# A change to a kernel

A Trainium2 kernel in Tile for eight cores. Each change is traced through the code before it is run; then its result is given, and at the end why.

## The inputs

From the reference program:

~~~python
D_MODEL = 1024
BATCH = 1
SEQ = 256
DEPTH = 1
DA_HEADS = 4
DA_HD = 64
DA_WIDTH = DA_HEADS * 2 * DA_HD
ML_HEADS = 4
ML_HD = 128
ML_WIDTH = ML_HEADS * ML_HD
CONV_W = 4
CHUNK = 64
Q_BLOCK = 128
N_GROUPS = 4
EXPERTS_PER_GROUP = 8
TOP_K = 2
D_EXPERT = 256
EPS = 1e-6
IN_SIZES = (DA_WIDTH, DA_WIDTH, DA_WIDTH,
            2 * ML_WIDTH, ML_WIDTH, ML_WIDTH,
            2 * ML_HEADS,
            D_MODEL, D_MODEL)
N_IN = sum(IN_SIZES)
kernel_name = 'hybrid_diffattn_mlstm_hmoe_adaln'
_drawn_inputs = setup_float32
def setup_float32(seed: int = 0) -> dict:
    key = jax.random.key(0)
    ks = jax.random.split(key, 32)
    L, D, G, E, F = DEPTH, D_MODEL, N_GROUPS, EXPERTS_PER_GROUP, D_EXPERT
    nrm = lambda k, shape, s: jax.random.normal(k, shape, jnp.float32) * s
    f_bias = jnp.broadcast_to(jnp.linspace(3.0, 6.0, ML_HEADS, dtype=jnp.float32), (L, ML_HEADS))
    b_if = jnp.concatenate([nrm(ks[5], (L, ML_HEADS), 0.1),
                            f_bias + nrm(ks[6], (L, ML_HEADS), 0.1)], axis=-1)
    return {
        'x': nrm(ks[0], (BATCH, SEQ, D), 1.0),
        'c': nrm(ks[1], (BATCH, D), 1.0),
        'w_ada': nrm(ks[2], (L, D, 6 * D), 0.5 * D ** -0.5),
        'b_ada': nrm(ks[3], (L, 6 * D), 0.01),
        'norm1': 1.0 + nrm(ks[4], (L, D), 0.02),
        'w_in': nrm(ks[7], (L, D, N_IN), D ** -0.5),
        'b_if': b_if,
        'conv_w': nrm(ks[8], (L, CONV_W, 2 * ML_WIDTH), CONV_W ** -0.5),
        'conv_b': nrm(ks[9], (L, 2 * ML_WIDTH), 0.01),
        'lam_q1': nrm(ks[10], (L, DA_HD), 0.1),
        'lam_k1': nrm(ks[11], (L, DA_HD), 0.1),
        'lam_q2': nrm(ks[12], (L, DA_HD), 0.1),
        'lam_k2': nrm(ks[13], (L, DA_HD), 0.1),
        'diff_norm': 1.0 + nrm(ks[14], (L, 2 * DA_HD), 0.02),
        'mlstm_norm': 1.0 + nrm(ks[15], (L, ML_HD), 0.02),
        'w_br_a': nrm(ks[16], (L, DA_WIDTH, D), DA_WIDTH ** -0.5),
        'w_br_m': nrm(ks[17], (L, ML_WIDTH, D), ML_WIDTH ** -0.5),
        'w_out': nrm(ks[18], (L, D, D), D ** -0.5),
        'norm2': 1.0 + nrm(ks[19], (L, D), 0.02),
        'w_rg': nrm(ks[20], (L, D, G), D ** -0.5),
        'b_rg': nrm(ks[21], (L, G), 0.01),
        'w_re': nrm(ks[22], (L, D, G * E), D ** -0.5),
        'b_re': nrm(ks[23], (L, G * E), 0.01),
        'w_e1': nrm(ks[24], (L, G, E, D, F), D ** -0.5),
        'w_e3': nrm(ks[25], (L, G, E, D, F), D ** -0.5),
        'w_e2': nrm(ks[26], (L, G, E, F, D), F ** -0.5),
        'norm_f': 1.0 + nrm(ks[27], (D,), 0.02),
    }
def setup_float32(seed=0):
    import zlib
    import numpy as np
    out = dict(_drawn_inputs(seed))
    spreads = {}
    factors = {'b_ada': 4.398,
     'norm1': 6.064,
     'conv_b': 64.0,
     'lam_q1': 8.0,
     'lam_q2': 4.417,
     'diff_norm': 8.0,
     'mlstm_norm': 8.0,
     'norm2': 4.487,
     'b_rg': 8.0,
     'b_re': 8.0,
     'norm_f': 9.676}
    for name, (base, spread) in spreads.items():
        noise = np.random.default_rng([zlib.crc32(name.encode()), seed]).standard_normal(out[name].shape)
        drawn = base * np.exp(spread * noise) if base else spread * noise
        out[name] = __import__('jax').numpy.asarray(drawn.astype(out[name].dtype))
    for name, factor in factors.items():
        out[name] = (out[name] * factor).astype(out[name].dtype)
    return out
def setup_inputs():
    return {k: jnp.asarray(v).astype(jnp.bfloat16) for k, v in setup_float32(0).items()}
~~~

## The kernel

This version passes the check below. Parts that the changes do not touch are left out, as marked.

~~~python
import numpy as np
import ml_dtypes
from concourse import mybir
import concourse.bass as bass
F32 = mybir.dt.float32
BF = mybir.dt.bfloat16
F16 = mybir.dt.float16
AF = mybir.ActivationFunctionType
ALU = mybir.AluOpType
AX = mybir.AxisListType
EPS = 1e-6
TAGS = {
    "w2": "A", "htf0": "B", "gt2b": "B", "htf1": "B1", "h2g": "B1", "x_sb": "C", "h2row": "K", "XT": "D", "wada1": "D",
    "eo": "E", "og_": "F", "w_g": "G", "ym": "G",  "fo": "I",
    "xo": "I", "hT": "K", "yr5": "C", "junk2": "L", "gd": "L", "gth": "N", "sl": "N", "xg": "K", "w_head": "E",
"t1": "qk", "t2": "W", "o2": "cvx", "h2b": "Pm", "h2": "U", "x2": "raw", "xa": "og", "xs2": "og2",
    "ktmp": "Pt", "dq": "cv", "dk": "th", "sc": "qk", "pr": "W", "A": "Pm", "At": "Pt", "p1": "U",
}
CAP = 64
ALLC = ("core_a", "core_b", "hbm")
GROUPS = [list(range(8))]
def input_shard_spec():
    return {
        "w_ada": (None, ALLC, None),
        "c": (None, ALLC),
        "w_e1": (None, None, ALLC, None, None),
        "w_e3": (None, None, ALLC, None, None),
        "w_e2": (None, None, ALLC, None, None),
    }
# ... lines 30 to 42 left out
def _static_tables():
    ident = np.eye(128)
    ones = np.ones((128, 128))
    t16 = np.tile(np.eye(16), (8, 1))
    tri = (np.arange(128)[:, None] < np.arange(128)[None, :]) * 1.0
    iota = np.tile(np.arange(1, 4 * CAP + 1), (128, 1))
    jbase = np.tile(np.tile(np.arange(4) * CAP + 1.0, 2), (128, 1))
    a = np.concatenate([ident, ones, t16], axis=1).astype(ml_dtypes.bfloat16)
    b = np.concatenate([tri, iota, jbase], axis=1).astype(ml_dtypes.bfloat16)
    return a, b
def kernel(tc, ins, outs):
    nc = tc.nc
    out = outs[0]
    V, S, P, T, SP = nc.vector, nc.scalar, nc.gpsimd, nc.tensor, nc.sync
    ET = mybir.EngineType
    tabs_t, small_t = (nc.inline_tensor(a, name=n) for a, n in zip(_core_tables(), ("tabs_t", "small_t")))
    ca_t, cb_t = (nc.inline_tensor(a, name=n) for a, n in zip(_static_tables(), ("ca_t", "cb_t")))
    def wait_for(ins_, prev):
        tc.add_manual_dep(ins_.ins, prev.ins.name, mybir.DependencyInfo(mybir.DependencyClass.Sync, mybir.DependencyReason.DATA), reason="pace")
    with tc.sbuf_pool(name="sb", bufs=1) as sb, tc.psum_pool(name="ps", bufs=8) as psp, tc.manual_schedule(engines={ET.PE, ET.Activation, ET.SP, ET.DVE}):
        def psum(dt=F32):
            return psp.tile([128, 512 if dt == F32 else 1024], dt, name="pst", tag="ps")
        def tl(shape, dt=F32, name=None):
            return sb.tile(list(shape), dt, name=name, tag=TAGS.get(name, name))
        def warm(n, cols=256):
            ps = psum()
            for _ in range(n):
                T.matmul(ps[:, 0:cols], lhsT=wz[:, 0:128], rhs=wz[:, 0:cols], start=True, stop=True)
        wz = tl([128, 256], BF, "wz")
        V.memset(wz[:], 0.0)
        c_sb = tl([128, 1], BF, "c_sb")
        SP.dma_start(out=c_sb[:], in_=ins["c"].rearrange("a b -> b a"))
        wada1 = tl([128, 2048], BF, "wada1")
        SP.dma_start(out=wada1[:], in_=ins["w_ada"][0][:, 0:2048])
        S.preload_act_table_set("natural_log_exp_and_others")
        ca = tl([128, 272], BF, "ca")
        SP.dma_start(out=ca[:], in_=ca_t[:])
        x_sb = tl([128, 2, 1024], BF, "x_sb")
        x2d = ins["x"][0]
        for t in range(2):
            SP.dma_start(out=x_sb[:, t, :], in_=x2d[t * 128:(t + 1) * 128, :])
        identb, onesb, t16b = ca[:, 0:128], ca[:, 128:256], ca[:, 256:272]
        prow = tl([64, 128], BF, "prow")
        SP.dma_start(out=prow[0:48, :], in_=ins["b_ada"][0].rearrange("(j f) -> j f", f=128))
        SP.dma_start(out=prow[48:56, :], in_=ins["norm1"][0].rearrange("(j f) -> j f", f=128))
        SP.dma_start(out=prow[56:64, :], in_=ins["norm2"][0].rearrange("(j f) -> j f", f=128))
        pid = nc.partition_id()
        hh = nc.s_assert_within(pid >> 1, 0, 3, skip_runtime_bounds_check_because="partition_id() is below 8, so half of it is below 4")
        ff = pid & 1
        w_in = ins["w_in"][0].rearrange("(k p) n -> p k n", p=128)
        w_if = tl([128, 8, 8], BF, "w_if")
        w_head = tl([128, 8, 512], BF, "w_head")
        paced = []
        def load(o, i, eng=SP, depth=3):
            d = eng.dma_start(out=o, in_=i)
            if len(paced) >= depth:
                wait_for(d, paced[-depth])
            paced.append(d)
            return d
        def load_head(i, k0=0, k1=8):
            load(w_head[:, k0:k1, i * 128:(i + 1) * 128], w_in[:, k0:k1, bass.ds(ff * 1536 + hh * 128 + i * 512, 128)])
        load_head(0, 0, 4)
        SP.dma_start(out=w_if[:], in_=w_in[:, :, 3584:3592])
        cw = ins["conv_w"][0]
        cbias = ins["conv_b"][0].rearrange("(a f) -> a f", f=512)
        crow = tl([16, 128], BF, "crow")
        for a in range(2):
            SP.dma_start(out=crow[4 * a:4 * a + 4, :], in_=cw[:, bass.ds(a * 512 + hh * 128, 128)])
        SP.dma_start(out=crow[8:10, :], in_=cbias[:, bass.ds(hh * 128, 128)])
        rowp = tl([1, 556], BF, "rowp")
        off = 0
        for n, w in (("diff_norm", 128), ("mlstm_norm", 128), ("lam_q1", 64), ("lam_q2", 64), ("lam_k1", 64), ("lam_k2", 64), ("b_rg", 4), ("b_re", 32), ("b_if", 8)):
            SP.dma_start(out=rowp[0:1, off:off + w], in_=ins[n][0:1, :])
            off += w
        smallc = tl([128, 2], F32, "smallc")
        SP.dma_start(out=smallc[:], in_=small_t[bass.ds(pid, 1), :, :].rearrange("a p f -> (a p) f"))
        epsb = tl([128, 2], F32, "epsb")
        V.memset(epsb[:, 0:1], EPS)
        V.memset(epsb[:, 1:2], -0.5)
        def rsqrt_act(o, ss, n, tmp):
            S.activation(tmp, ss, AF.Ln, bias=epsb[0:ss.shape[0], 0:1], scale=1.0 / n)
            S.activation(o, tmp, AF.Exp, scale=-0.5)
        sc_t = tl([128, 4], F32, "sc_t")
        S.activation(sc_t[:, 0:1], c_sb[:], AF.Exp, scale=-1.0)
        V.tensor_scalar(sc_t[:, 1:2], sc_t[:, 0:1], 1.0, None, op0=ALU.add)
        V.reciprocal(sc_t[:, 2:3], sc_t[:, 1:2])
        V.tensor_tensor(sc_t[:, 3:4], c_sb[:], sc_t[:, 2:3], op=ALU.mult)
        cs2 = tl([128, 2], BF, "cs2")
        V.tensor_copy(cs2[:, 0:1], sc_t[:, 3:4])
        V.tensor_tensor(cs2[:, 1:2], sc_t[:, 3:4], cs2[:, 0:1], op=ALU.subtract)
        cf = tl([128, 272], F32, "cf")
        V.tensor_copy(cf[:], ca[:])
        identf, onesf, t16f = cf[:, 0:128], cf[:, 128:256], cf[:, 256:272]
        def mod_part(w, nb, name):
            ncol = 16 * nb
            ps = psum()
            for j in range(ncol):
                T.matmul(ps[:, 2 * j:2 * j + 2], lhsT=w[:, j * 128:(j + 1) * 128], rhs=cs2[:], start=True, stop=True)
            part = tl([128, ncol], F32, name + "_part")
            V.tensor_reduce(part[:], ps[:, 0:2 * ncol].rearrange("p (j a) -> p j a", a=2), axis=AX.X, op=ALU.add)
            return part
        def mod_send(part, nb, name):
            ps2 = psum()
            row = tl([16, nb, 128], F32, name + "_row")
            for b in range(nb):
                T.transpose(ps2[0:16, b * 128:(b + 1) * 128], part[:, b * 16:(b + 1) * 16], identf)
            cp = V.tensor_copy(row[:].rearrange("p b f -> p (b f)"), ps2[0:16, 0:nb * 128])
            rec = tl([128, nb, 128], F32, name + "_rec")
            with tc.collective(replica_groups=GROUPS, shared_outs=[rec[:]], sems=1, stream=name) as cc:
                inc = cc.remote_dma_broadcast_einops(rec[:].rearrange("p b f -> p (b f)"), row[:].rearrange("p b f -> p (b f)"), remote_sem=cc.sems[0], repeat="R q f -> S (R q) f")
                cc.wait_inc(cc.sems[0], inc, acquire=[rec[:]])
            return rec, cp
        def mod_sum(rec, nb):
            ps = psum()
            for b in range(nb):
                T.matmul(ps[:, b * 16:(b + 1) * 16], lhsT=rec[:, b, :], rhs=t16f, start=True, stop=True)
            return ps
        warm(13)
        rec1, e1_src = mod_send(mod_part(wada1, 1, "e1"), 1, "e1")
        load_head(1, 0, 4)
        wait_for(paced[-1], e1_src)
        load_head(0, 4, 8)
        load_head(1, 4, 8)
        tabs = tl([128, 640], BF, "tabs")
        load_head(2)
        load(tabs[:], tabs_t[bass.ds(pid, 1), :, :].rearrange("a p f -> (a p) f"))
        load_head(3)
        alibi, caus, leb = tabs[:, 0:384], tabs[:, 384:512], tabs[:, 512:640]
        w_g = tl([128, 8, 256], BF, "w_g")
        for i, base in enumerate((3592, 4616)):
            load(w_g[:, :, i * 128:(i + 1) * 128], w_in[:, :, bass.ds(pid * 128 + base, 128)])
        wada2 = tl([128, 4096], BF, "wada2")
        for i in range(4):
            load(wada2[:, i * 1024:(i + 1) * 1024], ins["w_ada"][0][:, 2048 + i * 1024:3072 + i * 1024])
        gf = tl([16, 1024], BF, "gf")
        load(gf[:], ins["norm_f"].rearrange("(a f) -> a f", a=1).broadcast_to([16, 1024]))
        xo = tl([16, 2, 1024], BF, "xo")
        load(xo[:], x2d.rearrange("(t s) d -> s t d", t=2)[bass.ds(pid * 16, 16), :, :])
        cb = tl([128, 128 + 4 * CAP + 8], BF, "cb")
        load(cb[:], cb_t[:])
        trib, iotab, jbase = cb[:, 0:128], cb[:, 128:128 + 4 * CAP], cb[:, 128 + 4 * CAP:]
        w_br = tl([128, 8, 1024], BF, "w_br")
        for a, n in enumerate(("w_br_a", "w_br_m")):
            src = ins[n][0].rearrange("(k p) n -> p k n", p=128)
            for k in range(4):
                load(w_br[:, 4 * a + k, :], src[:, k, :])
        w_out = tl([128, 8, 1024], BF, "w_out")
        src = ins["w_out"][0].rearrange("(k p) n -> p k n", p=128)
        for k in range(8):
            load(w_out[:, k, :], src[:, k, :])
        w_r = tl([128, 8, 36], BF, "w_r")
        load(w_r[:, :, 0:4], ins["w_rg"][0].rearrange("(k p) n -> p k n", p=128))
        load(w_r[:, :, 4:36], ins["w_re"][0].rearrange("(k p) n -> p k n", p=128))
        w13 = tl([128, 4, 2, 8, 256], BF, "w13")
        def load_w13(j):
            for a, n in enumerate(("w_e1", "w_e3")):
                src = ins[n][0, j, 0].rearrange("(k p) f -> p k f", p=128)
                for k in range(2):
                    load(w13[:, j, a, 4 * k:4 * k + 4], src[:, 4 * k:4 * k + 4, :])
# ... lines 202 to 208 left out
            S.activation(junk[:, 0:512], x_sb[:, t, 0:512], AF.Square, accum_out=ssp4[:, 0, t:t + 1])
            V.scalar_tensor_tensor(junk2[:, 0:512], in0=x_sb[:, t, 512:1024], scalar=1.0, in1=x_sb[:, t, 512:1024], op0=ALU.mult, op1=ALU.mult, accum_out=ssp4[:, 1, t:t + 1])
        V.tensor_tensor(ss[:], ssp4[:, 0, :], ssp4[:, 1, :], op=ALU.add)
        rs = tl([128, 4], F32, "rs")
        rsqrt_act(rs[:, 0:2], ss[:], 1024, rs[:, 2:4])
        dg = tl([128, 2, 2, 128], BF, "dg")
        for t in range(2):
            V.tensor_scalar(dg[:, t, 0, :], identb, rs[:, t:t + 1], None, op0=ALU.mult)
        for t in range(2):
            V.scalar_tensor_tensor(dg[:, t, 1, :], in0=identb, scalar=rs[:, t:t + 1], in1=dg[:, t, 0, :], op0=ALU.mult, op1=ALU.subtract)
        psP = psum(BF)
        T.transpose(psP[:, 0:64], prow[0:64, :], identb[0:64, 0:64])
        pT = tl([128, 64], F32, "pT")
        V.tensor_copy(pT[:], psP[:, 0:64])
        cT = tl([128, 10], F32, "cT")
        hT = tl([128, 2, 8, 256], BF, "hT")
        htfs = [tl([128, 4, 256], F32, "htf%d" % i) for i in range(2)]
        def htf(k):
            return htfs[k // 4][:, k % 4, :]
        xps = []
        def x_t(k2):
            ps = psum()
            xps.append(ps)
            for kk in range(2):
                k = 2 * k2 + kk
                for t in range(2):
                    for a in range(2):
                        T.matmul(ps[:, kk * 256 + t * 128:kk * 256 + (t + 1) * 128], lhsT=x_sb[:, t, k * 128:(k + 1) * 128],
                                 rhs=dg[:, t, a, :], start=(a == 0), stop=(a == 1))
        x_t(0)
        x_t(1)
        m1 = mod_sum(rec1, 1)
        b1 = tl([128, 8], F32, "b1")
        s1 = tl([128, 8], F32, "s1")
        V.scalar_tensor_tensor(s1[:], in0=m1[:, 8:16], scalar=1.0, in1=pT[:, 8:16], op0=ALU.add, op1=ALU.add)
        V.tensor_tensor(b1[:], m1[:, 0:8], pT[:, 0:8], op=ALU.add)
        V.tensor_tensor(s1[:], s1[:], pT[:, 48:56], op=ALU.mult)
        x_t(2)
        x_t(3)
        T.transpose(psP[:, 64:74], crow[0:10, :], identb[0:10, 0:10])
        if_bank = psum()
        q_bank = psum()
        k_bank = psum()
        rb1 = psum()
        if_ps = [if_bank[:, 0:2], if_bank[:, 2:4]]
        rb2 = if_bank[:, 64:108]
        q_ps, k_ps = q_bank[:, 0:256], k_bank[:, 0:256]
        wif2 = [w_if[:, k, :][:, bass.ds(hh, 2, step=4)] for k in range(8)]
        def proj_a(k, a):
            st = dict(stop=(k == 7 and a == 1), skip_group_check=True)
            first = k == 0 and a == 0
            for t in range(2):
                T.matmul(if_ps[t], lhsT=hT[:, a, k, t * 128:(t + 1) * 128], rhs=wif2[k], start=(first and t == 0), **st)
            T.matmul(q_ps, lhsT=w_head[:, k, 0:128], rhs=hT[:, a, k, :], start=first, **st)
            T.matmul(k_ps, lhsT=w_head[:, k, 128:256], rhs=hT[:, a, k, :], start=first, **st)
        def h_lo(k):
            (P if k in (2, 5) else V).tensor_tensor(hT[:, 1, k, :], htf(k), hT[:, 0, k, :], op=ALU.subtract)
        for k in range(8):
            src = xps[k // 2][:, (k % 2) * 256:(k % 2) * 256 + 256]
            S.activation(htf(k), src, AF.Identity, bias=b1[:, k:k + 1], scale=s1[:, k:k + 1])
            V.tensor_copy(hT[:, 0, k, :], htf(k))
            if k > 0:
                h_lo(k - 1)
            proj_a(k, 0)
            if k > 1:
                proj_a(k - 2, 1)
            if k == 4:
                T.matmul(rb1[:, 0:512], lhsT=onesb[0:1, :], rhs=rowp[0:1, 0:512], start=True, stop=True)
                T.matmul(rb2, lhsT=onesb[0:1, :], rhs=rowp[0:1, 512:556], start=False, stop=True, skip_group_check=True)
        h_lo(7)
        rowb = tl([128, 556], F32, "rowb")
        S.copy(rowb[:, 0:512], rb1[:, 0:512])
        V.tensor_copy(rowb[:, 512:556], rb2)
        V.tensor_copy(cT[:], psP[:, 64:74])
        lef = tl([128, 128], F32, "lef")
        P.tensor_copy(lef[:], leb)
        lamp = tl([128, 2, 64], F32, "lamp")
        P.tensor_tensor(lamp[:].rearrange("p a e -> p (a e)"), rowb[:, 256:384], rowb[:, 384:512], op=ALU.mult)
        gain = tl([128, 3, 128], F32, "gain")
        for a in range(2):
            P.tensor_scalar(gain[:, 1 + a, :], rowb[:, a * 128:(a + 1) * 128], smallc[:, a:a + 1], None, op0=ALU.mult)
        P.tensor_tensor(gain[:, 0, :], gain[:, 1, :], gain[:, 2, :], op=ALU.add)
        proj_a(6, 1)
        proj_a(7, 1)
        def projR(w, t, c0, ncol, ps, k0=0, k1=8):
            for k in range(k0, k1):
                for a in range(2):
                    T.matmul(ps, lhsT=hT[:, a, k, t * 128:(t + 1) * 128], rhs=w[:, k, c0:c0 + ncol], start=(k == 0 and a == 0), stop=(k == 7 and a == 1))
        raw = tl([128, 2, 128], F32, "raw")
        yst = tl([128, 4, 2], F32, "yst")
        ysq = tl([128, 2, 128], F32, "ysq")
        y = tl([128, 2, 128], F32, "y")
        gth = tl([128, 2, 256], F16, "gth")
        v_sb = tl([128, 2, 128], F32, "v_sb")
        BLK = ((0, 0), (1, 0), (1, 1))
        def scores(ps, lq, rk, start=True):
            T.matmul(ps[:, 128:384], lhsT=lq[:, 128:256], rhs=rk[:, 0:256], start=start, stop=True, skip_group_check=True)
            T.matmul(ps[:, 0:128], lhsT=lq[:, 0:128], rhs=rk[:, 0:128], start=False, stop=True, skip_group_check=True)
        def transposed(mat, mt):
            tp = [psum(), psum()]
            for i in (1, 2):
                T.transpose(tp[1][:, i * 128:(i + 1) * 128], mat[:, i * 128:(i + 1) * 128], identf)
            T.transpose(tp[0][:, 0:128], mat[:, 0:128], identf)
            S.copy(mt[:, 128:384], tp[1][:, 128:384])
            V.tensor_copy(mt[:, 0:128], tp[0][:, 0:128])
        def weighted(mt):
            o = psum()
            T.matmul(o[:, 128:256], lhsT=mt[:, 128:256], rhs=v_sb[:, 0, :], start=True, stop=False)
            T.matmul(o[:, 128:256], lhsT=mt[:, 256:384], rhs=v_sb[:, 1, :], start=False, stop=True)
            T.matmul(o[:, 0:128], lhsT=mt[:, 0:128], rhs=v_sb[:, 0, :], start=True, stop=True)
            return o
        gbank = psum()
        T.matmul(gbank[:, 0:1], lhsT=wz[:, 0:128], rhs=wz[:, 0:1], start=True, stop=True)
        JS = ((1, slice(128, 384)), (0, slice(0, 128)))
        def gate(t, k0, k1):
            projR(w_g, t, 0, 256, gbank[:, t * 256:(t + 1) * 256], k0, k1)
        with tc.If(ff > 0) as cmp:
            ifv = tl([128, 2, 2], F32, "ifv")
            bif = rowb[:, 548:556][:, bass.ds(hh, 2, step=4)]
            V.tensor_tensor(ifv[:], if_bank[:, 0:4].rearrange("p (t a) -> p t a", t=2), bif.unsqueeze(1).broadcast_to([128, 2, 2]), op=ALU.add)
            lf = tl([128, 4, 2], F32, "lf")
            V.scalar_tensor_tensor(lf[:, 0, :], in0=ifv[:, :, 1], scalar=-1.0, in1=ifv[:, :, 1], op0=ALU.mult, op1=ALU.min)
            cv = tl([128, 2, 256], F32, "cv")
            V.tensor_scalar(cv[:, 0, :], q_ps, cT[:, 3:4], cT[:, 8:9], op0=ALU.mult, op1=ALU.add)
            S.activation(lf[:, 1, :], lf[:, 0, :], AF.Exp)
            S.activation(lf[:, 2, :], lf[:, 1, :], AF.Ln, bias=1.0)
            S.activation(cv[:, 1, :], k_ps, AF.Identity, bias=cT[:, 9:10], scale=cT[:, 7:8])
            S.preload_act_table_set("exp_and_others")
            def tap(a, j):
                sh = 3 - j
                V.scalar_tensor_tensor(cv[:, a, sh:256], in0=(q_ps, k_ps)[a][:, 0:256 - sh], scalar=cT[:, 4 * a + j:4 * a + j + 1], in1=cv[:, a, sh:256], op0=ALU.mult, op1=ALU.add)
            vo0, vo1 = psum()[:, 0:256], psum()[:, 0:256]
            projR(w_head, 0, 256, 256, vo0, 0, 4)
            V.scalar_tensor_tensor(lf[:, 3, :], in0=ifv[:, :, 1], scalar=0.0, in1=lf[:, 2, :], op0=ALU.min, op1=ALU.subtract)
            ub = psum()
            ups, bps = ub[:, 0:384], ub[:, 384:386]
            T.matmul(bps[:, 0:1], lhsT=lef[:], rhs=lf[:, 3, 0:1], start=True, stop=False, skip_group_check=True)
            T.matmul(bps[:, 1:2], lhsT=onesf, rhs=lf[:, 3, 0:1], start=False, stop=False, skip_group_check=True)
            T.matmul(bps[:, 1:2], lhsT=lef[:], rhs=lf[:, 3, 1:2], start=False, stop=True, skip_group_check=True)
            projR(w_head, 0, 256, 256, vo0, 4, 8)
            tap(0, 2)
            tap(0, 1)
            tap(0, 0)
            u = tl([128, 2], F32, "u")
            V.tensor_tensor(u[:], ifv[:, :, 0], bps[:, 0:2], op=ALU.subtract)
            Bm = tl([128, 2], F32, "Bm")
            V.tensor_copy(Bm[:], bps[:, 0:2])
            ubc = [u[:, t:t + 1].broadcast_to([128, 128]) for t in range(2)]
            T.matmul(ups[:, 0:128], lhsT=identb, rhs=caus, start=False, stop=False, skip_group_check=True)
            T.matmul(ups[:, 256:384], lhsT=identb, rhs=caus, start=False, stop=False, skip_group_check=True)
            for i, t in enumerate((0, 0, 1)):
                T.matmul(ups[:, i * 128:(i + 1) * 128], lhsT=ubc[t], rhs=identf, start=False, stop=(i == 2), skip_group_check=True)
            projR(w_head, 1, 256, 256, vo1, 0, 4)
            tap(1, 2)
            tap(1, 1)
            tap(1, 0)
            og = tl([128, 2, 128], F32, "og")
            S.copy(v_sb[:, 0, :], vo0[:, 0:128])
            S.activation(og[:, 0, :], vo0[:, 128:256], AF.Tanh, scale=0.5)
            th = tl([128, 2, 256], F32, "th")
            qk = tl([128, 2, 256], F32, "qk")
            for a in range(2):
                S.activation(th[:, a, :], cv[:, a, :], AF.Tanh, scale=0.5)
            mm = tl([128, 4, 2], F32, "mm")
            V.tensor_reduce(mm[:, 0, 1:2], ups[:, 128:384], axis=AX.X, op=ALU.max)
            V.tensor_reduce(mm[:, 0, 0:1], ups[:, 0:128], axis=AX.X, op=ALU.max)
            V.scalar_tensor_tensor(qk[:, 0, :], in0=th[:, 0, :], scalar=1.0, in1=cv[:, 0, :], op0=ALU.add, op1=ALU.mult)
            V.tensor_scalar(mm[:, 2, :], mm[:, 0, :], 0.0, -1.0, op0=ALU.max, op1=ALU.mult)
            V.scalar_tensor_tensor(qk[:, 1, :], in0=th[:, 1, :], scalar=1.0, in1=cv[:, 1, :], op0=ALU.add, op1=ALU.mult)
            qps = psum()
            scores(qps, qk[:, 0, :], qk[:, 1, :])
            projR(w_head, 1, 256, 256, vo1, 4, 8)
            W = tl([128, 384], F32, "W")
            for J, cs in JS:
                S.activation(W[:, cs], ups[:, cs], AF.Exp, bias=mm[:, 2, J:J + 1])
            S.copy(v_sb[:, 1, :], vo1[:, 0:128])
            S.activation(og[:, 1, :], vo1[:, 128:256], AF.Tanh, scale=0.5)
            V.tensor_tensor(mm[:, 3, :], mm[:, 2, :], Bm[:], op=ALU.subtract)
            emj = tl([128, 2], F32, "emj")
            S.activation(emj[:], mm[:, 3, :], AF.Exp)
            den = tl([128, 4, 2], F32, "den")
            Pm = tl([128, 384], F32, "Pm")
            for J, cs in JS:
                V.scalar_tensor_tensor(Pm[:, cs], in0=qps[:, cs], scalar=0.25 * 128 ** -0.5, in1=W[:, cs], op0=ALU.mult, op1=ALU.mult, accum_out=den[:, 0, J:J + 1])
            Pt = tl([128, 384], F32, "Pt")
            transposed(Pm, Pt)
            gate(0, 0, 2)
            V.scalar_tensor_tensor(den[:, 1, :], in0=den[:, 0, :], scalar=-1.0, in1=emj[:], op0=ALU.mult, op1=ALU.max)
            V.tensor_tensor(den[:, 2, :], den[:, 1, :], den[:, 0, :], op=ALU.max)
            V.reciprocal(den[:, 3, :], den[:, 2, :])
            og2 = tl([128, 2, 128], F32, "og2")
            P.tensor_scalar(og2[:], og[:], 0.5, 0.5, op0=ALU.mult, op1=ALU.add)
            ml_o = weighted(Pt)
            gate(0, 2, 8)
            gate(1, 0, 8)
            for J in (1, 0):
                V.scalar_tensor_tensor(raw[:, J, :], in0=ml_o[:, J * 128:(J + 1) * 128], scalar=den[:, 3, J:J + 1], in1=og2[:, J, :], op0=ALU.mult, op1=ALU.mult)
        with cmp.Else():
            dq = tl([128, 256], F32, "dq")
            S.activation(dq[:], q_ps[:, 0:256], AF.Copy, scale=0.125)
            S.preload_act_table_set("exp_and_others")
            dk = tl([128, 256], F32, "dk")
            V.tensor_copy(dk[:], k_ps[:, 0:256])
            lams = tl([128, 6], F32, "lams")
            V.tensor_reduce(lams[:, 0:2], lamp[:], axis=AX.X, op=ALU.add)
            S.activation(lams[:, 2:4], lams[:, 0:2], AF.Exp)
            V.tensor_tensor(lams[:, 4:5], lams[:, 3:4], lams[:, 2:3], op=ALU.subtract)
            V.tensor_scalar(lams[:, 5:6], lams[:, 4:5], -0.2, None, op0=ALU.add)
            vs = [psum()[:, 0:128], psum()[:, 0:128]]
            sps = [psum(), psum()]
            for c in range(2):
                T.matmul(sps[c][:, 0:384], lhsT=identb, rhs=alibi, start=True, stop=False, skip_group_check=True)
            projR(w_head, 0, 256, 128, vs[0], 0, 2)
            for c in range(2):
                scores(sps[c], dq[c * 64:(c + 1) * 64, :], dk[c * 64:(c + 1) * 64, :], start=False)
            projR(w_head, 0, 256, 128, vs[0], 2, 8)
            projR(w_head, 1, 256, 128, vs[1])
            gate(0, 0, 8)
            dm = tl([128, 2, 2], F32, "dm")
            pr = tl([128, 2, 384], F32, "pr")
            rsum = tl([128, 2, 2], F32, "rsum")
            rr = tl([128, 2, 2], F32, "rr")
            for c in range(2):
                for J, cs in JS:
                    V.tensor_reduce(dm[:, c, J:J + 1], sps[c][:, cs], axis=AX.X, op=ALU.max, negate=True)
                for J, cs in JS:
                    S.activation(pr[:, c, cs], sps[c][:, cs], AF.Exp, bias=dm[:, c, J:J + 1], accum_out=rsum[:, c, J:J + 1])
            V.tensor_scalar(rr[:, 0, :], rsum[:, 0, :], lams[:, 5:6], None, op0=ALU.mult)
            A = tl([128, 384], F32, "A")
            V.reciprocal(rr[:, 1, :], rsum[:, 1, :])
            V.tensor_tensor(rr[:, 1, :], rr[:, 0, :], rr[:, 1, :], op=ALU.mult)
            for J, cs in JS:
                V.scalar_tensor_tensor(A[:, cs], in0=pr[:, 1, cs], scalar=rr[:, 1, J:J + 1], in1=pr[:, 0, cs], op0=ALU.mult, op1=ALU.add)
            for t in range(2):
                S.copy(v_sb[:, t, :], vs[t])
            At = tl([128, 384], F32, "At")
            transposed(A, At)
            V.reciprocal(rr[:, 0, :], rsum[:, 0, :])
            gate(1, 0, 2)
            da_o = weighted(At)
            gate(1, 2, 8)
            for J in (1, 0):
                V.tensor_scalar(raw[:, J, :], da_o[:, J * 128:(J + 1) * 128], rr[:, 0, J:J + 1], None, op0=ALU.mult)
        S.activation(ysq[:, 0, :], raw[:, 0, :], AF.Square, scale=128 ** -0.5, accum_out=yst[:, 0, 0:1])
        V.scalar_tensor_tensor(ysq[:, 1, :], in0=raw[:, 1, :], scalar=1.0 / 128, in1=raw[:, 1, :], op0=ALU.mult, op1=ALU.mult, accum_out=yst[:, 0, 1:2])
        V.tensor_scalar(yst[:, 1, :], yst[:, 0, :], EPS, None, op0=ALU.add)
        P.tensor_tensor(yst[:, 2, :], yst[:, 1, :], epsb[:, 1:2].broadcast_to([128, 2]), op=ALU.pow)
        ymsg = tl([128, 2, 2, 128], BF, "ymsg")
        V.tensor_tensor(y[:], raw[:], gain[:, 0, :].unsqueeze(1).broadcast_to([128, 2, 128]), op=ALU.mult)
        S.activation(ymsg[:, 1, 0, :], y[:, 1, :], AF.Copy, scale=yst[:, 2, 1:2])
        S.activation(gth[:].rearrange("p t f -> p (t f)"), gbank[:, 0:512], AF.Tanh, scale=0.5)
        V.tensor_scalar(ymsg[:, 0, 0, :], y[:, 0, :], yst[:, 2, 0:1], None, op0=ALU.mult)
        for J in range(2):
            V.scalar_tensor_tensor(ymsg[:, J, 1, :], in0=y[:, J, :], scalar=yst[:, 2, J:J + 1], in1=ymsg[:, J, 0, :], op0=ALU.mult, op1=ALU.subtract)
        grec = tl([128, 512], F16, "grec")
        with tc.collective(replica_groups=GROUPS, shared_outs=[grec[:]], sems=1, stream="e2g") as cc:
            inc = cc.remote_dma_broadcast_einops(grec[:], gth[:].rearrange("p t f -> p (t f)"), remote_sem=cc.sems[0], rearrange="R (S q) f -> S (R q) f")
            cc.wait_inc(cc.sems[0], inc, acquire=[grec[:]])
        yrec = tl([128, 512], BF, "yrec")
        with tc.collective(replica_groups=GROUPS, shared_outs=[yrec[:]], sems=1, stream="e2y") as cc:
            inc = cc.remote_dma_broadcast_einops(yrec[:], ymsg[:].rearrange("p a b e -> p (a b e)"), remote_sem=cc.sems[0], rearrange="R (S q) f -> S (R q) f")
            cc.wait_inc(cc.sems[0], inc, acquire=[yrec[:]])
        part2 = mod_part(wada2, 2, "e1b")
        xop = psum(BF)
        for k in range(8):
            for hf in range(2):
                T.transpose(xop[:, k * 32 + hf * 16:k * 32 + hf * 16 + 16], xo[:, hf, k * 128:(k + 1) * 128], identb[0:16, 0:16])
        xoT = tl([128, 8, 32], F32, "xoT")
        S.copy(xoT[:].rearrange("p k s -> p (k s)"), xop[:, 0:256])
        S.preload_act_table_set("natural_log_exp_and_others")
        warm(8)
        yps = psum(BF)
        for ab in range(4):
            T.transpose(yps[:, ab * 128:(ab + 1) * 128], yrec[:, ab * 128:(ab + 1) * 128], identb)
        yT = tl([128, 2, 2, 4, 2, 16], BF, "yT")
        V.tensor_copy(yT[:].rearrange("p t b h a q -> p (t b h a q)"), yps[:, 0:512])
        yTv = yT[:].rearrange("p t b h a q -> p a h b t q")
        gpsT = psum(F16)
        idh = tl([128, 128], F16, "idh")
        P.tensor_copy(idh[:], identb)
        bp = [psum(), psum()]
        def branch(c, a):
            for d in range(4):
                for kt in range(4):
                    T.matmul(bp[c][:, (a * 4 + d) * 64:(a * 4 + d + 1) * 64], lhsT=w_br[:, a * 4 + kt, (4 * c + d) * 128:(4 * c + d + 1) * 128], rhs=yTv[:, a, kt], start=(kt == 0), stop=(kt == 3))
# ... lines 494 to 499 left out
        def gated(c):
            pv = bp[c][:].rearrange("p (x b s) -> p x b s", x=8, b=2)
            V.tensor_tensor(t1[:, c].rearrange("p a d s -> p (a d) s"), pv[:, :, 1, :], t2[:, c].rearrange("p a d s -> p (a d) s"), op=ALU.add)
            V.tensor_tensor(t1[:, c], t1[:, c], gT[:, :, 4 * c:4 * c + 4, :], op=ALU.mult)
            V.tensor_tensor(mg[:, c], t1[:, c, 0], t1[:, c, 1], op=ALU.add)
            V.tensor_copy(mT[:, 4 * c:4 * c + 4, 0:32], mg[:, c])
            V.tensor_tensor(mT[:, 4 * c:4 * c + 4, 32:64], mg[:, c], mT[:, 4 * c:4 * c + 4, 0:32], op=ALU.subtract)
# ... lines 507 to 518 left out
        gated(0)
        warm(3)
        ops = [psum(), psum()]
        def outp(c):
            for dt in range(8):
                for kt in range(4 * c, 4 * c + 4):
                    T.matmul(ops[c][:, dt * 64:(dt + 1) * 64], lhsT=w_out[:, kt, dt * 128:(dt + 1) * 128], rhs=mT[:, kt, :], start=(kt == 4 * c), stop=(kt == 4 * c + 3))
# ... lines 526 to 537 left out
        gd = tl([128, 8, 128], BF, "gd")
        P.tensor_tensor(gd[:], identb.unsqueeze(1).broadcast_to([128, 8, 128]), gt2[:].unsqueeze(2).broadcast_to([128, 8, 128]), op=ALU.mult)
        outp(1)
        x2 = tl([128, 8, 32], F32, "x2")
        o2 = tl([128, 2, 8, 2, 32], F32, "o2")
        def bc(t):
            return t[:].unsqueeze(2).broadcast_to([128, 8, 32])
# ... lines 545 to 554 left out
        V.tensor_reduce(sqr[:], sq[:].rearrange("p k s -> p s k"), axis=AX.X, op=ALU.add)
        warm(10)
        ssp = psum()
        T.matmul(ssp[:, 0:32], lhsT=onesf, rhs=sqr[:], start=True, stop=True)
# ... lines 559 to 567 left out
        h2row = tl([16, 2, 1024], BF, "h2row")
        def h2_rows(hf):
            for k in range(8):
                T.transpose(hps[hf][0:16, k * 128:(k + 1) * 128], h2b[:, 0, k, hf * 16:(hf + 1) * 16], identb)
        warm(9)
        lps = psum()
        for a in range(2):
            for hf in range(2):
                for k in range(8):
                    T.matmul(lps[0:16, hf * 36:hf * 36 + 36], lhsT=h2b[:, a, k, hf * 16:(hf + 1) * 16], rhs=w_r[:, k, :], start=(a == 0 and hf == 0 and k == 0), stop=(a == 1 and k == 7), skip_group_check=True)
        h2_rows(0)
        h2_rows(1)
        S.copy(h2row[:, 0, :], hps[0][0:16, :])
        L = tl([16, 72], F32, "L")
# ... lines 582 to 619 left out
        for j in range(4):
            src = ins["w_e2"][0, j, 0].rearrange("(k p) d -> p k d", p=128)
            for k in range(2):
                load(w2[:, j, k], src[:, k, :])
# ... lines 624 to 637 left out
        P.tensor_copy(x2b[:], x2[:])
        warm(26)
        gmine = gall[:].rearrange("p (x e) -> p x e", e=8)[:, :, bass.ds(pid, 1)].rearrange("p x o -> p (x o)")
        M4 = tl([128, 8], BF, "M4")
        V.tensor_scalar(M4[:], gmine, 0.0, None, op0=ALU.is_gt)
# ... lines 643 to 647 left out
        T.matmul(pps[:, 4:8], lhsT=trib, rhs=M4[:, 4:8], start=False, stop=True)
        warm(7)
        pos = tl([128, 4, 8], F32, "pos")
        V.scalar_tensor_tensor(pos[:, 0, :], in0=pps[:, 0:8], scalar=float(CAP), in1=M4[:], op0=ALU.is_lt, op1=ALU.mult)
# ... lines 652 to 655 left out
        NS = 4 * CAP
        Sm = tl([128, 2, NS], BF, "Sm")
        SG = tl([128, 2, NS], BF, "SG")
# ... lines 659 to 662 left out
        XT = tl([128, 8, NS], BF, "XT")
# ... lines 664 to 674 left out
        GT = tl([128, 2, 2, 128], BF, "GT")
        gtps = psum(BF)
        for pr_ in range(2):
            for t in range(2):
                T.transpose(gtps[:, (pr_ * 2 + t) * 128:(pr_ * 2 + t + 1) * 128], SG[:, t, pr_ * 128:(pr_ + 1) * 128], identb)
        hid = tl([128, 4, 2, CAP], BF, "hid")
        sl = tl([128, 4, 2, CAP], F32, "sl")
        eo = tl([128, 2, 1024], BF, "eo")
        ym = tl([128, 2, 1024], BF, "ym")
        def ffn1(j):
            fp = psum()
            for w in range(2):
                for f in range(2):
                    for k in range(8):
                        T.matmul(fp[:, (w * 2 + f) * CAP:(w * 2 + f + 1) * CAP], lhsT=w13[:, j, w, k, f * 128:(f + 1) * 128], rhs=XT[:, k, j * CAP:(j + 1) * CAP], start=(k == 0), stop=(k == 7))
            S.activation(sl[:, j].rearrange("p f s -> p (f s)"), fp[:, 0:2 * CAP], AF.Silu)
            if j == 0:
                S.copy(GT[:].rearrange("p a t s -> p (a t s)"), gtps[:, 0:512])
            V.tensor_tensor(hid[:, j].rearrange("p f s -> p (f s)"), sl[:, j].rearrange("p f s -> p (f s)"), fp[:, 2 * CAP:4 * CAP], op=ALU.mult)
        def ffn2(pr_, dh):
            op = psum()
            for f in range(2):
                for jj in range(2):
                    j = pr_ * 2 + jj
                    T.matmul(op[jj * 64:(jj + 1) * 64, :], lhsT=hid[:, j, f, :], rhs=w2[:, j, f, dh * 512:(dh + 1) * 512], start=(f == 0), stop=(f == 1), skip_group_check=True)
            V.tensor_tensor(eo[:, pr_, dh * 512:(dh + 1) * 512], op[:], gt2b[:, dh * 512:(dh + 1) * 512], op=ALU.mult)
        yp = {}
        def scat(t, dh, pr_):
            if pr_ == 0:
                yp[t, dh] = psum()
            T.matmul(yp[t, dh][:], lhsT=GT[:, pr_, t, :], rhs=eo[:, pr_, dh * 512:(dh + 1) * 512], start=(pr_ == 0), stop=(pr_ == 1))
# ... lines 706 to 725 left out
        for t in range(2):
            for dh in range(2):
                x3[t, dh] = psum()
                for k in range(4):
                    T.matmul(x3[t, dh][0:16, k * 128:(k + 1) * 128], lhsT=x2b[:, 4 * dh + k, t * 16:(t + 1) * 16], rhs=identb, start=(k == 0), stop=False, skip_group_check=True)
        for t in range(2):
            with tc.collective(replica_groups=GROUPS, shared_outs=[yr5[:, t, :]], sems=1, stream="e5%d" % t) as cc:
# ... lines 733 to 738 left out
        def gained(t, dh):
            V.tensor_tensor(xg[:, t, dh * 512:(dh + 1) * 512], x3[t, dh][0:16, :], gf[:, dh * 512:(dh + 1) * 512], op=ALU.mult)
        def rstd(t):
            V.scalar_tensor_tensor(fs[:, t, 2:3], in0=fs[:, t, 0:1], scalar=EPS, in1=fs[:, t, 1:2], op0=ALU.add, op1=ALU.add)
            P.tensor_tensor(fs[:, t, 3:4], fs[:, t, 2:3], epsb[0:16, 1:2], op=ALU.pow)
        def scaled(t):
            V.tensor_scalar(fo[:, t, :], xg[:, t, :], fs[:, t, 3:4], None, op0=ALU.mult)
# ... lines 746 to 755 left out
        for t in range(2):
            with tc.collective(replica_groups=GROUPS, shared_outs=[og_[:, t, :]], sems=1, stream="e6%d" % t) as cc:
                inc = cc.remote_dma_broadcast_einops(og_[:, t, :], fo[:, t, :], remote_sem=cc.sems[0], repeat="R q f -> S (R q) f")
                cc.wait_inc(cc.sems[0], inc, acquire=[og_[:, t, :]])
            SP.dma_start(out=ov_[t], in_=og_[:, t, :])
~~~

## The check

Each version is built for the chip and then run in the instruction-level simulator with its race detector on. The run must end, and the outputs must be finite and agree with the reference within bounds. A version can fail by a data race, a semaphore race, a deadlock, NaN or inf, wrong values, a read of memory that it has not written, or a refusal by the build. The simulator fills memory that was never written with NaN and refuses most reads of bytes that still belong to an earlier tile. Tile gives a tile its slot at its first write; tiles of one tag take their slots in the order in which the code first writes them, while other ready work may be reordered; a deadlock over slots is found when the kernel is built.

## Change 1, to the kernel above

~~~diff
--- before.py
+++ after.py
@@ -81,6 +81,11 @@
         x2d = ins["x"][0]
         for t in range(2):
             SP.dma_start(out=x_sb[:, t, :], in_=x2d[t * 128:(t + 1) * 128, :])
+        rowp = tl([1, 556], BF, "rowp")
+        off = 0
+        for n, w in (("diff_norm", 128), ("mlstm_norm", 128), ("lam_q1", 64), ("lam_q2", 64), ("lam_k1", 64), ("lam_k2", 64)):
+            P.dma_start(out=rowp[0:1, off:off + w], in_=ins[n][0:1, :])
+            off += w
         identb, onesb, t16b = ca[:, 0:128], ca[:, 128:256], ca[:, 256:272]
         prow = tl([64, 128], BF, "prow")
         SP.dma_start(out=prow[0:48, :], in_=ins["b_ada"][0].rearrange("(j f) -> j f", f=128))
@@ -103,19 +108,6 @@
             load(w_head[:, k0:k1, i * 128:(i + 1) * 128], w_in[:, k0:k1, bass.ds(ff * 1536 + hh * 128 + i * 512, 128)])
         load_head(0, 0, 4)
         SP.dma_start(out=w_if[:], in_=w_in[:, :, 3584:3592])
-        cw = ins["conv_w"][0]
-        cbias = ins["conv_b"][0].rearrange("(a f) -> a f", f=512)
-        crow = tl([16, 128], BF, "crow")
-        for a in range(2):
-            SP.dma_start(out=crow[4 * a:4 * a + 4, :], in_=cw[:, bass.ds(a * 512 + hh * 128, 128)])
-        SP.dma_start(out=crow[8:10, :], in_=cbias[:, bass.ds(hh * 128, 128)])
-        rowp = tl([1, 556], BF, "rowp")
-        off = 0
-        for n, w in (("diff_norm", 128), ("mlstm_norm", 128), ("lam_q1", 64), ("lam_q2", 64), ("lam_k1", 64), ("lam_k2", 64), ("b_rg", 4), ("b_re", 32), ("b_if", 8)):
-            SP.dma_start(out=rowp[0:1, off:off + w], in_=ins[n][0:1, :])
-            off += w
-        smallc = tl([128, 2], F32, "smallc")
-        SP.dma_start(out=smallc[:], in_=small_t[bass.ds(pid, 1), :, :].rearrange("a p f -> (a p) f"))
         epsb = tl([128, 2], F32, "epsb")
         V.memset(epsb[:, 0:1], EPS)
         V.memset(epsb[:, 1:2], -0.5)
@@ -163,6 +155,18 @@
         wait_for(paced[-1], e1_src)
         load_head(0, 4, 8)
         load_head(1, 4, 8)
+        cw = ins["conv_w"][0]
+        cbias = ins["conv_b"][0].rearrange("(a f) -> a f", f=512)
+        crow = tl([16, 128], BF, "crow")
+        for a in range(2):
+            SP.dma_start(out=crow[4 * a:4 * a + 4, :], in_=cw[:, bass.ds(a * 512 + hh * 128, 128)])
+        SP.dma_start(out=crow[8:10, :], in_=cbias[:, bass.ds(hh * 128, 128)])
+        off = 512
+        for n, w in (("b_rg", 4), ("b_re", 32), ("b_if", 8)):
+            SP.dma_start(out=rowp[0:1, off:off + w], in_=ins[n][0:1, :])
+            off += w
+        smallc = tl([128, 2], F32, "smallc")
+        SP.dma_start(out=smallc[:], in_=small_t[bass.ds(pid, 1), :, :].rearrange("a p f -> (a p) f"))
         tabs = tl([128, 640], BF, "tabs")
         load_head(2)
         load(tabs[:], tabs_t[bass.ds(pid, 1), :, :].rearrange("a p f -> (a p) f"))
@@ -235,17 +239,17 @@
                     for a in range(2):
                         T.matmul(ps[:, kk * 256 + t * 128:kk * 256 + (t + 1) * 128], lhsT=x_sb[:, t, k * 128:(k + 1) * 128],
                                  rhs=dg[:, t, a, :], start=(a == 0), stop=(a == 1))
-        x_t(0)
-        x_t(1)
+        warm(20)
         m1 = mod_sum(rec1, 1)
         b1 = tl([128, 8], F32, "b1")
         s1 = tl([128, 8], F32, "s1")
         V.scalar_tensor_tensor(s1[:], in0=m1[:, 8:16], scalar=1.0, in1=pT[:, 8:16], op0=ALU.add, op1=ALU.add)
         V.tensor_tensor(b1[:], m1[:, 0:8], pT[:, 0:8], op=ALU.add)
         V.tensor_tensor(s1[:], s1[:], pT[:, 48:56], op=ALU.mult)
+        x_t(0)
+        x_t(1)
         x_t(2)
         x_t(3)
-        T.transpose(psP[:, 64:74], crow[0:10, :], identb[0:10, 0:10])
         if_bank = psum()
         q_bank = psum()
         k_bank = psum()
@@ -288,8 +292,12 @@
         for a in range(2):
             P.tensor_scalar(gain[:, 1 + a, :], rowb[:, a * 128:(a + 1) * 128], smallc[:, a:a + 1], None, op0=ALU.mult)
         P.tensor_tensor(gain[:, 0, :], gain[:, 1, :], gain[:, 2, :], op=ALU.add)
+        T.transpose(psP[:, 64:74], crow[0:10, :], identb[0:10, 0:10])
         proj_a(6, 1)
         proj_a(7, 1)
+        hf = tl([128, 8, 256], F16, "hf")
+        for i in range(2):
+            P.tensor_copy(hf[:, 4 * i:4 * i + 4, :], htfs[i][:])
         def projR(w, t, c0, ncol, ps, k0=0, k1=8):
             for k in range(k0, k1):
                 for a in range(2):
@@ -321,7 +329,8 @@
         T.matmul(gbank[:, 0:1], lhsT=wz[:, 0:128], rhs=wz[:, 0:1], start=True, stop=True)
         JS = ((1, slice(128, 384)), (0, slice(0, 128)))
         def gate(t, k0, k1):
-            projR(w_g, t, 0, 256, gbank[:, t * 256:(t + 1) * 256], k0, k1)
+            for k in range(k0, k1):
+                T.matmul(gbank[:, t * 256:(t + 1) * 256], lhsT=hf[:, k, t * 128:(t + 1) * 128], rhs=w_g[:, k, :], start=(k == 0), stop=(k == 7))
         with tc.If(ff > 0) as cmp:
             ifv = tl([128, 2, 2], F32, "ifv")
             bif = rowb[:, 548:556][:, bass.ds(hh, 2, step=4)]
@@ -358,7 +367,7 @@
             T.matmul(ups[:, 256:384], lhsT=identb, rhs=caus, start=False, stop=False, skip_group_check=True)
             for i, t in enumerate((0, 0, 1)):
                 T.matmul(ups[:, i * 128:(i + 1) * 128], lhsT=ubc[t], rhs=identf, start=False, stop=(i == 2), skip_group_check=True)
-            projR(w_head, 1, 256, 256, vo1, 0, 4)
+            projR(w_head, 1, 256, 256, vo1, 0, 5)
             tap(1, 2)
             tap(1, 1)
             tap(1, 0)
@@ -377,7 +386,7 @@
             V.scalar_tensor_tensor(qk[:, 1, :], in0=th[:, 1, :], scalar=1.0, in1=cv[:, 1, :], op0=ALU.add, op1=ALU.mult)
             qps = psum()
             scores(qps, qk[:, 0, :], qk[:, 1, :])
-            projR(w_head, 1, 256, 256, vo1, 4, 8)
+            projR(w_head, 1, 256, 256, vo1, 5, 8)
             W = tl([128, 384], F32, "W")
             for J, cs in JS:
                 S.activation(W[:, cs], ups[:, cs], AF.Exp, bias=mm[:, 2, J:J + 1])
@@ -392,14 +401,14 @@
                 V.scalar_tensor_tensor(Pm[:, cs], in0=qps[:, cs], scalar=0.25 * 128 ** -0.5, in1=W[:, cs], op0=ALU.mult, op1=ALU.mult, accum_out=den[:, 0, J:J + 1])
             Pt = tl([128, 384], F32, "Pt")
             transposed(Pm, Pt)
-            gate(0, 0, 2)
+            gate(0, 0, 3)
             V.scalar_tensor_tensor(den[:, 1, :], in0=den[:, 0, :], scalar=-1.0, in1=emj[:], op0=ALU.mult, op1=ALU.max)
             V.tensor_tensor(den[:, 2, :], den[:, 1, :], den[:, 0, :], op=ALU.max)
             V.reciprocal(den[:, 3, :], den[:, 2, :])
             og2 = tl([128, 2, 128], F32, "og2")
             P.tensor_scalar(og2[:], og[:], 0.5, 0.5, op0=ALU.mult, op1=ALU.add)
             ml_o = weighted(Pt)
-            gate(0, 2, 8)
+            gate(0, 3, 8)
             gate(1, 0, 8)
             for J in (1, 0):
                 V.scalar_tensor_tensor(raw[:, J, :], in0=ml_o[:, J * 128:(J + 1) * 128], scalar=den[:, 3, J:J + 1], in1=og2[:, J, :], op0=ALU.mult, op1=ALU.mult)
@@ -423,7 +432,6 @@
                 scores(sps[c], dq[c * 64:(c + 1) * 64, :], dk[c * 64:(c + 1) * 64, :], start=False)
             projR(w_head, 0, 256, 128, vs[0], 2, 8)
             projR(w_head, 1, 256, 128, vs[1])
-            gate(0, 0, 8)
             dm = tl([128, 2, 2], F32, "dm")
             pr = tl([128, 2, 384], F32, "pr")
             rsum = tl([128, 2, 2], F32, "rsum")
@@ -442,11 +450,13 @@
             for t in range(2):
                 S.copy(v_sb[:, t, :], vs[t])
             At = tl([128, 384], F32, "At")
+            warm(4)
+            gate(0, 0, 6)
             transposed(A, At)
             V.reciprocal(rr[:, 0, :], rsum[:, 0, :])
-            gate(1, 0, 2)
+            gate(0, 6, 8)
             da_o = weighted(At)
-            gate(1, 2, 8)
+            gate(1, 0, 8)
             for J in (1, 0):
                 V.tensor_scalar(raw[:, J, :], da_o[:, J * 128:(J + 1) * 128], rr[:, 0, J:J + 1], None, op0=ALU.mult)
         S.activation(ysq[:, 0, :], raw[:, 0, :], AF.Square, scale=128 ** -0.5, accum_out=yst[:, 0, 0:1])
~~~

### Trace

1. The diff, hunk by hunk:
   - Hunk 1 creates `rowp` early and fills columns 0:512 by six `P.dma_start`.
   - Hunk 2 removes the early SP loads of `crow`, `rowp` and `smallc`.
   - Hunk 3 issues `crow`, `rowp[0:1, 512:556]` and `smallc` on SP after `load_head(1, 4, 8)`.
   - Hunk 4 puts `warm(20)` before `mod_sum`, moves `x_t(0)` and `x_t(1)` below `s1`, and removes `T.transpose(psP[:, 64:74], crow[0:10, :], ...)` there.
   - Hunk 5 puts that transpose after the last `gain` line, and adds `hf`, an F16 [128, 8, 256] tile with tag "hf", filled by two Pool copies from `htfs`.
   - Hunk 6 makes `gate` one F16 by BF matmul per k into `gbank`.
   - Hunks 7 to 9 shift the k splits of `vo1` and of `gate` in the If branch.
   - Hunks 10 and 11 move the `gate` calls in the Else branch and add `warm(4)`.

2. `rowp` offsets. Early part: 128+128+64+64+64+64 = 512, so the Pool DMAs write 0:512 and `off` ends at 512. Late part: b_rg 512:516, b_re 516:548, b_if 548:556. The readers of `rowp` are `rowp[0:1, 0:512]` and `rowp[0:1, 512:556]` at k == 4; of their copy `rowb`, `bif` reads `rowb[:, 548:556]`. Every byte has a writer earlier in the code, and the layout is unchanged. The DMAs carry no cast, since the inputs are bfloat16 and `rowp` is BF. Two queues write disjoint bytes, and Tile derives the waits of both matmuls from the tile accesses.

3. `crow` and `smallc`. `crow[0:10]` is written by three DMAs on rows 0:4, 4:8 and 8:10 before the transpose at its new place. `smallc` is written before the `gain` lines, its printed readers. `hh` and `pid` are defined earlier. The late SP position only delays them.

4. PSUM slots around `x_t`. The tag "ps" has 8 slots. First writes now run: psP, the tile of `warm(20)`, m1, xps[0..3], if_bank, q_bank, k_bank, rb1. The first eight are psP, warm, m1, four xps and if_bank. q_bank is ninth and takes the slot of the warm tile, which has no reader. k_bank can take m1's slot, free after `b1` and `s1`. rb1 is first written at k == 4, when xps[0] has been read for k = 0 and k = 1. Does any of these wait on a later instruction? m1 is read by DVE lines placed before `x_t(0)`, and xps[0] by the activations of k = 0, 1, so no cycle shows here. Lines 202 to 208 are left out and are not needed for this count, since their tiles come earlier.

5. `psP` and `cT`. Writers and readers of `psP` in the order of the new code:
   - `T.transpose(psP[:, 0:64], prow[0:64, :], ...)` writes columns 0:64.
   - `V.tensor_copy(pT[:], psP[:, 0:64])` reads 0:64.
   - The loop over k runs, then `S.copy(rowb...)` and `V.tensor_copy(rowb[:, 512:556], rb2)`.
   - `V.tensor_copy(cT[:], psP[:, 64:74])` reads 64:74.
   - Then come `lef`, `lamp`, `gain`, and only then `T.transpose(psP[:, 64:74], crow[0:10, :], ...)`.

   Does the diff also move the `cT` copy? Hunk 4 ends with an offset of +4 (235 to 239, equal lengths of 17), and hunk 5 starts at 288 to 292, also +4. Nothing between them changed, and the `cT` line lies between them. Hunk 5 inserts the transpose after the `gain` line as context shows, so the copy stays ahead of it.

6. What the copy reads. Is there another writer of columns 64:74 of this tile? The printed lines name `psP` only in the two transposes and two copies. The BF transpose of 64 columns fills bytes 0:128 of the bank in each partition; columns 64:74 are bytes 128:148. Could the later transpose be ordered before the copy? Dependencies follow program order: the copy is traced first, so the later transpose becomes a write after that read and must wait for it. DVE and PE are both in the manual schedule as well. So on every schedule the copy reads bytes that this tile never wrote: either never-written PSUM, or bytes left by an earlier tile in that slot. The Trainium skill's PSUM page says that `has_written` clearing does not touch data, so nothing supplies values there. The check refuses either kind of read. The copy sits outside `tc.If`, so all eight cores execute it, although only the `ff > 0` branch uses `cT`.

7. `hf`. It is written by Pool from SBUF `htfs`, whose eight k slices are all written by the activations in the loop. Pool touches no PSUM here. The later `for hf in range(2)` rebinds the Python name, which `gate` reads as a closure; every call of `gate` is traced inside the If and Else, ahead of those loops, so the tile is still meant. The tile grows SBUF by 8·256·2 = 4096 bytes per partition; the total cannot be formed because lines are left out. F16 lhsT against BF rhs are both 2-byte floats; the Trainium skill does not say whether they may be mixed.

8. `gate` groups. If branch: gate(0,0,3), gate(0,3,8), gate(1,0,8): k = 0 starts, k = 7 stops, each k once. Else: 0:6, 6:8, then t = 1 over 0:8. The start of t = 1 clears the bank's bits, but t = 0 has finished its group and its data remain. The halves are disjoint columns of `gbank`. The `vo1` split 0:5 then 5:8 covers each k once.

9. Else-branch slots. `gbank`, `if_bank`, `q_bank` and `k_bank`, written before the `tc.If` and read in it or after it, hold four; two `sps` and two `vs` take the other four, and the warm tile and the two of tp take slots freed in the branch. Tile `o` of `weighted` can reuse the warm slot or the slots of `vs` after `S.copy(v_sb...)`, which precedes `transposed`. This closes.

10. Weighing. The certain fault is the `cT` copy of `psP[:, 64:74]` ahead of its only writer, reached on every core and schedule before either branch runs. Should the read be let through, NaN or wrong convolution weights would follow in the odd cores, but the refused read comes first. The open point of mixed operand types in `gate`, with the space total, is a lesser chance of a build refusal. The forecast is a read of memory that was never written or belongs to another tile.

Verdict before the run: it reads memory that it has not written, or goes out of bounds (chance of passing: 3 in 100).

### Result

The version read memory that it had not written, or went out of bounds.

~~~text
concourse.bass_interp.WorkerFailure: Worker process crashed during simulation: 1 (exit code 1), 2 (exit code 1), 3 (exit code 1), 4 (exit code 1), 5 (exit code 1), 6 (exit code 1), 7 (exit code 1), 8 (exit code 1)
Worker 1 raised RuntimeError: Attempt to read data for psum tensor pst_273 (id: 4) accessed memory that's uninitialized
(The other workers' errors are in this exception's `raised`, and on stderr.)
~~~

## Trying a fix

Steps 5 and 6 found this: `V.tensor_copy(cT[:], psP[:, 64:74])` precedes the only writer of those columns. The uninitialized psum tensor `pst_273` is that `psP` tile, and workers 1 to 8 fail because the copy stands outside `tc.If`. The copy must follow the moved transpose.

~~~diff
--- before.py
+++ after.py
@@ -284,5 +284,4 @@
         S.copy(rowb[:, 0:512], rb1[:, 0:512])
         V.tensor_copy(rowb[:, 512:556], rb2)
-        V.tensor_copy(cT[:], psP[:, 64:74])
         lef = tl([128, 128], F32, "lef")
         P.tensor_copy(lef[:], leb)
@@ -294,4 +293,5 @@
         P.tensor_tensor(gain[:, 0, :], gain[:, 1, :], gain[:, 2, :], op=ALU.add)
         T.transpose(psP[:, 64:74], crow[0:10, :], identb[0:10, 0:10])
+        V.tensor_copy(cT[:], psP[:, 64:74])
         proj_a(6, 1)
         proj_a(7, 1)
~~~

The copy now reads ten columns that the transpose has written, and the readers of `cT` in the If branch still come later. `psP` keeps its slot a little longer, but `gbank`, the next first write under that tag, follows the copy, so no slot cycle is added. The failing version reached the simulator, so its build accepted `hf` and its space. What remains is the F16 by BF `gate` product, which the first fault may have hidden, and its accuracy. Chance of passing: 87 in 100.

The patched version passed the check.

The run confirms that the copy lacked its writer: with the copy behind the transpose the whole check passes. Both edits serve the one move, so the patch cures the fault and takes back no line of the change. It gives up only the early place of the `cT` copy, which now follows the `crow` transpose on DVE. The F16 by BF `gate` product passed in the simulator; the patched version was not run on a chip.

## Why change 1 failed

A read sees only what precedes it in code order; a write traced later merely waits for that read. Tile takes its dependencies from that order. Before the change the `crow` transpose stood after `x_t(3)`, ahead of the copy, and protected it. A chip would be harmed too (not run): by the code, `cT` would take whatever the bank held, and cores with `ff > 0` use it as convolution weights and bias.

The trace in hindsight. Steps 5 and 6 decided it: step 5 used the hunk headers to show that the `cT` copy had not moved, and step 6 found no other printed writer of columns 64:74. Step 6 left open whether the bytes were never written or belonged to an earlier tile; the message says uninitialized. The doubt in step 7 about F16 against BF operands in `gate`, and about space for the 4096 bytes of `hf`, is settled for the build and simulator by the patched version, which keeps both; on a chip it is not run. Step 7's space total rested on left-out lines, as it said.

To carry over. When a change moves a producer later, such as a transpose into part of a PSUM tile, find every read that touches any of those columns and check that it still comes after the write in code order; a write to other columns of the same tile does not cover them.
